# Slot count of the shared SBUF working-tile tag in a single-core GLA plus MoBA hybrid layer

A Trainium2 kernel in Tile, reviewed for correctness before it was run.

## The reference

~~~python
import math
import jax
import jax.numpy as jnp
from jax import lax
import numpy as np
D_MODEL = 1024
BATCH = 1
SEQ = 512
DEPTH = 1
GLA_HEADS = 4
GLA_DK = 128
GLA_DV = 256
GLA_RANK = 16
GLA_TAU = 16.0
GLA_CHUNK = 64
MOBA_HEADS = 8
MOBA_DH = 64
MOBA_BLOCK = 256
MOBA_TOPK = 3
MOBA_Q_CHUNK = 16
REL_BUCKETS = 32
REL_MAX_DIST = 128
D_FF = 2816
CONV_W = 3
EPS = 1e-6
N_BRANCHES = 2
NEG_INF = -1e30
GLA_QK_W = GLA_HEADS * GLA_DK
GLA_V_W = GLA_HEADS * GLA_DV
MOBA_W = MOBA_HEADS * MOBA_DH
IN_SPLITS = (GLA_QK_W, GLA_QK_W, GLA_V_W, GLA_V_W, GLA_RANK, MOBA_W, MOBA_W, MOBA_W, N_BRANCHES * D_MODEL)
D_IN = 2 * GLA_QK_W + 2 * GLA_V_W + GLA_RANK + 3 * MOBA_W + N_BRANCHES * D_MODEL
kernel_name = 'gla_moba_gated_hybrid'
def rmsnorm(x, g):
    xf = x.astype(jnp.float32)
    y = xf * lax.rsqrt(jnp.mean(xf * xf, axis=-1, keepdims=True) + EPS)
    return (y * g.astype(jnp.float32)).astype(x.dtype)
def gla_chunked(q, k, v, log_a):
    B, T, H, DK = q.shape
    DV = v.shape[-1]
    C = GLA_CHUNK
    NC = T // C
    def to_chunks(t):
        return t.astype(jnp.float32).reshape(B, NC, C, H, t.shape[-1]).transpose(0, 3, 1, 2, 4)
    q, k, v, log_a = map(to_chunks, (q, k, v, log_a))
    q = q * (DK ** -0.5)
    b = jnp.cumsum(log_a, axis=3)
    b_last = b[:, :, :, -1:, :]
    q_dec = q * jnp.exp(b)
    k_dec = k * jnp.exp(-b)
    k_to_end = k * jnp.exp(b_last - b)
    causal = jnp.tril(jnp.ones((C, C), dtype=bool))
    attn = jnp.where(causal, jnp.einsum('bhnid,bhnjd->bhnij', q_dec, k_dec), 0.0)
    o_intra = jnp.einsum('bhnij,bhnjv->bhniv', attn, v)
    def step(S, inp):
        qc, kc, vc, dec = inp
        o = jnp.einsum('bhid,bhdv->bhiv', qc, S)
        S = S * dec[..., None] + jnp.einsum('bhjd,bhjv->bhdv', kc, vc)
        return S, o
    xs = (jnp.moveaxis(q_dec, 2, 0), jnp.moveaxis(k_to_end, 2, 0), jnp.moveaxis(v, 2, 0),
          jnp.moveaxis(jnp.exp(b_last[:, :, :, 0, :]), 2, 0))
    S0 = jnp.zeros((B, H, DK, DV), jnp.float32)
    _, o_inter = lax.scan(step, S0, xs)
    o = o_intra + jnp.moveaxis(o_inter, 0, 2)
    return o.transpose(0, 2, 3, 1, 4).reshape(B, T, H, DV)
def t5_bucket(rel):
    n = jnp.maximum(rel, 0)
    max_exact = REL_BUCKETS // 2
    nf = jnp.maximum(n, 1).astype(jnp.float32)
    large = max_exact + (jnp.log(nf / max_exact) / math.log(REL_MAX_DIST / max_exact)
                         * (REL_BUCKETS - max_exact)).astype(jnp.int32)
    large = jnp.minimum(large, REL_BUCKETS - 1)
    return jnp.where(n < max_exact, n, large)
def moba_attention(q, k, v, rel_bias):
    B, T, H, DH = q.shape
    NB = -(-T // MOBA_BLOCK)
    T_pad = NB * MOBA_BLOCK
    pad = ((0, 0), (0, T_pad - T), (0, 0), (0, 0))
    q, k, v = (jnp.pad(t, pad) for t in (q, k, v))
    QC = MOBA_Q_CHUNK
    NQ = T_pad // QC
    KSEL = min(MOBA_TOPK, NB)
    KB = KSEL * MOBA_BLOCK
    scale = DH ** -0.5
    k_blocks = k.transpose(0, 2, 1, 3).reshape(B, H, NB, MOBA_BLOCK, DH)
    v_blocks = v.transpose(0, 2, 1, 3).reshape(B, H, NB, MOBA_BLOCK, DH)
    k_mean = jnp.mean(k_blocks.astype(jnp.float32), axis=3)
    bias_tab = rel_bias.T.astype(jnp.float32)
    b_idx = jnp.arange(B)[:, None, None, None]
    h_idx = jnp.arange(H)[None, :, None, None]
    k_in_blk = jnp.arange(MOBA_BLOCK)
    q_chunks = q.transpose(0, 2, 1, 3).reshape(B, H, NQ, QC, DH).transpose(2, 0, 1, 3, 4)
    def one_chunk(args):
        qc, c = args
        q_pos = c * QC + jnp.arange(QC)
        q_blk = (c * QC) // MOBA_BLOCK
        gate = jnp.einsum('bhqd,bhnd->bhqn', qc.astype(jnp.float32), k_mean)
        gate = jnp.where(jnp.arange(NB) < q_blk, gate, -jnp.inf)
        _, sel = lax.top_k(gate, KSEL)
        sel_valid = jnp.repeat(sel < q_blk, MOBA_BLOCK, axis=-1)
        k_sel = k_blocks[b_idx, h_idx, sel].reshape(B, H, QC, KB, DH)
        v_sel = v_blocks[b_idx, h_idx, sel].reshape(B, H, QC, KB, DH)
        kpos_sel = (sel[..., None] * MOBA_BLOCK + k_in_blk).reshape(B, H, QC, KB)
        logit_sel = jnp.einsum('bhqd,bhqkd->bhqk', qc, k_sel).astype(jnp.float32) * scale
        logit_sel = logit_sel + bias_tab[h_idx, t5_bucket(q_pos[:, None] - kpos_sel)]
        logit_sel = jnp.where(sel_valid, logit_sel, NEG_INF)
        k_own = lax.dynamic_index_in_dim(k_blocks, q_blk, axis=2, keepdims=False)
        v_own = lax.dynamic_index_in_dim(v_blocks, q_blk, axis=2, keepdims=False)
        kpos_own = q_blk * MOBA_BLOCK + k_in_blk
        logit_own = jnp.einsum('bhqd,bhkd->bhqk', qc, k_own).astype(jnp.float32) * scale
        logit_own = logit_own + bias_tab[:, t5_bucket(q_pos[:, None] - kpos_own[None, :])]
        logit_own = jnp.where(kpos_own[None, :] <= q_pos[:, None], logit_own, NEG_INF)
        p = jax.nn.softmax(jnp.concatenate([logit_sel, logit_own], axis=-1), axis=-1).astype(v.dtype)
        return (jnp.einsum('bhqk,bhqkd->bhqd', p[..., :KB], v_sel)
                + jnp.einsum('bhqk,bhkd->bhqd', p[..., KB:], v_own))
    o = lax.map(one_chunk, (q_chunks, jnp.arange(NQ)))
    o = o.transpose(1, 0, 3, 2, 4).reshape(B, T_pad, H * DH)
    return o[:, :T]
def causal_dwconv(u, w, b):
    out = lax.conv_general_dilated(u, w[:, None, :].astype(u.dtype), window_strides=(1,),
                                   padding=[(CONV_W - 1, 0)], dimension_numbers=('NWC', 'WIO', 'NWC'),
                                   feature_group_count=u.shape[-1])
    return out + b.astype(u.dtype)
def hybrid_layer(x, rel_bias, norm_mix, w_in, w_lr_up, b_forget, gla_out_norm, w_branch_gla,
                 w_branch_moba, w_out, norm_ffn, w_up, conv_w, conv_b, w_down):
    B, T, _ = x.shape
    h = rmsnorm(x, norm_mix)
    proj = h @ w_in
    points = [int(p) for p in np.cumsum(IN_SPLITS)[:-1]]
    qa, ka, va, ra, a_lr, qb, kb, vb, gates = jnp.split(proj, points, axis=-1)
    log_a = jax.nn.log_sigmoid((a_lr @ w_lr_up + b_forget).astype(jnp.float32)) / GLA_TAU
    oa = gla_chunked(qa.reshape(B, T, GLA_HEADS, GLA_DK), ka.reshape(B, T, GLA_HEADS, GLA_DK),
                     va.reshape(B, T, GLA_HEADS, GLA_DV), log_a.reshape(B, T, GLA_HEADS, GLA_DK))
    oa = oa * lax.rsqrt(jnp.mean(oa * oa, axis=-1, keepdims=True) + EPS)
    oa = (oa.reshape(B, T, GLA_V_W) * gla_out_norm.astype(jnp.float32)).astype(x.dtype) * jax.nn.silu(ra)
    ob = moba_attention(qb.reshape(B, T, MOBA_HEADS, MOBA_DH), kb.reshape(B, T, MOBA_HEADS, MOBA_DH),
                        vb.reshape(B, T, MOBA_HEADS, MOBA_DH), rel_bias)
    g_a, g_b = jnp.split(jax.nn.sigmoid(gates), 2, axis=-1)
    mixed = g_a * (oa @ w_branch_gla) + g_b * (ob @ w_branch_moba)
    x = x + mixed @ w_out
    h = rmsnorm(x, norm_ffn)
    u = causal_dwconv(h @ w_up, conv_w, conv_b)
    a, bval = jnp.split(u, 2, axis=-1)
    return x + (jax.nn.silu(a) * bval) @ w_down
def setup_inputs(seed: int = 0) -> dict:
    key = jax.random.key(seed)
    ks = jax.random.split(key, 16)
    def nrm(k, shape, scale):
        return jax.random.normal(k, shape, jnp.float32) * scale
    return {
        'x': nrm(ks[0], (BATCH, SEQ, D_MODEL), 1.0),
        'rel_bias': nrm(ks[1], (REL_BUCKETS, MOBA_HEADS), 0.5),
        'norm_mix': 1.0 + nrm(ks[2], (DEPTH, D_MODEL), 0.05),
        'w_in': nrm(ks[3], (DEPTH, D_MODEL, D_IN), D_MODEL ** -0.5),
        'w_lr_up': nrm(ks[4], (DEPTH, GLA_RANK, GLA_QK_W), GLA_RANK ** -0.5),
        'b_forget': 1.0 + nrm(ks[5], (DEPTH, GLA_QK_W), 0.5),
        'gla_out_norm': 1.0 + nrm(ks[6], (DEPTH, GLA_V_W), 0.05),
        'w_branch_gla': nrm(ks[7], (DEPTH, GLA_V_W, D_MODEL), GLA_V_W ** -0.5),
        'w_branch_moba': nrm(ks[8], (DEPTH, MOBA_W, D_MODEL), MOBA_W ** -0.5),
        'w_out': nrm(ks[9], (DEPTH, D_MODEL, D_MODEL), D_MODEL ** -0.5),
        'norm_ffn': 1.0 + nrm(ks[10], (DEPTH, D_MODEL), 0.05),
        'w_up': nrm(ks[11], (DEPTH, D_MODEL, 2 * D_FF), D_MODEL ** -0.5),
        'conv_w': nrm(ks[12], (DEPTH, CONV_W, 2 * D_FF), CONV_W ** -0.5),
        'conv_b': nrm(ks[13], (DEPTH, 2 * D_FF), 0.02),
        'w_down': nrm(ks[14], (DEPTH, D_FF, D_MODEL), D_FF ** -0.5),
        'norm_final': 1.0 + nrm(ks[15], (D_MODEL,), 0.05),
    }
def reference(x, rel_bias, norm_mix, w_in, w_lr_up, b_forget, gla_out_norm, w_branch_gla,
              w_branch_moba, w_out, norm_ffn, w_up, conv_w, conv_b, w_down, norm_final):
    for l in range(DEPTH):
        x = hybrid_layer(x, rel_bias, norm_mix[l], w_in[l], w_lr_up[l], b_forget[l], gla_out_norm[l],
                         w_branch_gla[l], w_branch_moba[l], w_out[l], norm_ffn[l], w_up[l], conv_w[l],
                         conv_b[l], w_down[l])
    return rmsnorm(x, norm_final)
_drawn_inputs = setup_inputs
def setup_inputs(seed=0):
    import zlib
    import numpy as np
    out = dict(_drawn_inputs(seed))
    spreads = {}
    factors = {'gla_out_norm': 3.16, 'conv_b': 4.025}
    for name, (base, spread) in spreads.items():
        noise = np.random.default_rng([zlib.crc32(name.encode()), seed]).standard_normal(out[name].shape)
        drawn = base * np.exp(spread * noise) if base else spread * noise
        out[name] = jnp.asarray(drawn.astype(out[name].dtype))
    for name, factor in factors.items():
        out[name] = (out[name] * factor).astype(out[name].dtype)
    return out
~~~

## The kernel before

This version passed the check below.

~~~python
import math
from contextlib import ExitStack
import concourse.bass as bass
import concourse.masks as masks
import concourse.mybir as mybir
F32 = mybir.dt.float32
F32R = mybir.dt.float32r
BF16 = mybir.dt.bfloat16
I32 = mybir.dt.int32
ACT = mybir.ActivationFunctionType
OP = mybir.AluOpType
P = 128
T = 512
NT = T // P
D = 1024
KD = D // P
GH, DK, DV, RANK = 4, 128, 256, 16
TAU = 16.0
MH, DH = 8, 64
FF = 2816
NF = FF // P
EPS = 1e-6
NEG = -1e30
BUCKETS, MAXDIST = 32, 128
C_QA, C_KA, C_VA, C_RA, C_LR = 0, 512, 1024, 2048, 3072
C_QB, C_KB, C_VB, C_G = 3088, 3600, 4112, 4624
V_GMIX, V_BF, V_GON, V_GFFN, V_CB, V_CW = 0, 8, 12, 20, 28, 72
V_N = V_CW + 3 * 2 * NF
N_U, N_WR, N_WS = 73, 3, 4
AHEAD, N_IDLE, LAST, GLA_STEP = 3, 36, 3, 2
TAIL = (NT - 1, 1)
def hybrid_layer(tc, xT, x_nat, vecs, rel_bias, onehot, w_qa, w_t, w_lr, w_va, w_vb, w_lr_up,
                 w_gla, w_moba, w_out, w_up, w_down, g_fin, out):
    nc = tc.nc
    with ExitStack() as ctx:
        pool = lambda *a, **k: ctx.enter_context(tc.tile_pool(*a, **k))
        cst = pool(name="cst", bufs=1)
        wp = pool(name="wp", bufs=1)
        up = pool(name="up", bufs=1)
        sp = pool(name="sp", bufs=1)
        ps = pool(name="ps", bufs=1, space=bass.MemoryType.PSUM)
        dr = pool(name="dr", bufs=1, space=bass.MemoryType.DRAM)
        def U(name, dt=F32):
            return up.tile([P, T], dt, name=name, tag="u", bufs=N_U)
        def bank(name):
            return ps.tile([P, T], F32, name=name, tag="bank", bufs=8)
        def small(name, n=4):
            return sp.tile([P, n], F32, name=name, tag=f"small{n}", bufs=16)
        def split(hi, lo, src):
            return (nc.scalar.activation(hi, src, ACT.Copy).ins,
                    nc.vector.tensor_tensor(lo, src, hi.bitcast(F32), OP.subtract).ins)
        def pair(name, src):
            h, l = U(f"{name}_h", F32R), U(f"{name}_l", F32R)
            split(h, l, src)
            return h, l
        def mm3(o, a, b, start, stop):
            (ah, al), (bh, bl) = a, b
            nc.tensor.matmul(o, ah, bh, start=start, stop=False)
            nc.tensor.matmul(o, ah, bl, start=False, stop=False)
            nc.tensor.matmul(o, al, bh, start=False, stop=stop)
        def cut(t, sl):
            return t[0][:, sl], t[1][:, sl]
        jobs = []
        def job(name, src, run, after=None):
            jobs.append([name, src, run, after or []])
        def load(j):
            name, src = jobs[j][:2]
            raw = wp.tile([P, 1024], F32, name=f"{name}_r", tag="wr", bufs=N_WR)
            hi = wp.tile([P, 1024], F32R, name=f"{name}_h", tag="wh", bufs=N_WS)
            lo = wp.tile([P, 1024], F32R, name=f"{name}_l", tag="wl", bufs=N_WS)
            nc.sync.dma_start(raw, src)
            with tc.issue_after(start[0]), tc.issue_after(start[1]):
                split(hi, lo, raw)
            jobs[j][1] = (hi, lo)
        loaded = 0
        def ahead(n):
            nonlocal loaded
            while loaded < min(n, len(jobs)):
                load(loaded)
                loaded += 1
        def stream():
            for n in range(len(jobs)):
                ahead(n + 1 + AHEAD)
                jobs[n][2](jobs[n][1])
                for step in jobs[n][3]:
                    step()
        const = nc.const_aps.tensor(1.0, (P, P), BF16)
        idle = bank("idle")
        for _ in range(N_IDLE):
            nc.tensor.matmul(idle[:, 0:P], const, const, start=True, stop=True)
        warm = small("warm")
        nc.scalar.activation(warm, const[:, 0:NT], ACT.Exp)
        vec = cst.tile([P, V_N], F32, name="vec")
        xraw, wq, hT = [], [], []
        nc.scalar.dma_start(vec[:, 0:V_CB], vecs[:, 0:V_CB])
        for k in range(KD):
            xr, wr = U(f"xr{k}"), U(f"wqr{k}")
            nc.sync.dma_start(xr, xT[k])
            for c in ([bass.ts(0, T // 2), bass.ts(1, T // 2)] if k == 0 else [slice(0, T)]):
                nc.sync.dma_start(wr[:, c], w_qa[k][:, c])
            xraw.append(xr)
            wq.append(wr)
        nc.sync.dma_start(vec[:, V_CB:], vecs[:, V_CB:])
        rb = cst.tile([BUCKETS, MH], F32, name="rb")
        nc.sync.dma_start(rb, rel_bias)
        oh = U("oh")
        nc.sync.dma_start(oh[:BUCKETS, : 2 * P], onehot)
        lr_raw = cst.tile([P, KD, RANK], F32, name="lr_raw")
        nc.sync.dma_start(lr_raw, w_lr)
        wlu = U("wlu")
        nc.sync.dma_start(wlu, w_lr_up)
        xn = {}
        for i in range(NT):
            for half in range(2):
                xn[i, half] = U(f"xn{i}{half}")
                nc.sync.dma_start(xn[i, half], x_nat[bass.ts(i, P), bass.ts(half, T)])
        wqs = []
        for k in range(KD):
            g = vec[:, V_GMIX + k : V_GMIX + k + 1]
            h, l = U(f"hh{k}", F32R), U(f"hl{k}", F32R)
            wh, wl = U(f"wqh{k}", F32R), U(f"wql{k}", F32R)
            nc.scalar.activation(h, xraw[k], ACT.Copy, scale=g)
            if k == 0:
                with tc.manual_schedule(engines={mybir.EngineType.DVE}):
                    for n in range(2):
                        c = bass.ts(n, T // 2)
                        nc.vector.tensor_copy(wh[:, c], wq[k][:, c])
                        if n == 0:
                            nc.vector.scalar_tensor_tensor(l, xraw[k], g, h.bitcast(F32), OP.mult, OP.subtract)
                        nc.vector.tensor_tensor(wl[:, c], wq[k][:, c], wh[:, c].bitcast(F32), OP.subtract)
            else:
                nc.vector.scalar_tensor_tensor(l, xraw[k], g, h.bitcast(F32), OP.mult, OP.subtract)
                start = split(wh, wl, wq[k])
            hT.append((h, l))
            wqs.append((wh, wl))
        ident = cst.tile([P, P], F32, name="ident")
        masks.make_identity(nc, ident)
        ones = cst.tile([P, 1], F32, name="ones")
        nc.gpsimd.memset(ones, 1.0)
        mhalf = cst.tile([P, NT], F32, name="mhalf")
        nc.gpsimd.memset(mhalf, -0.5)
        chain = cst.tile([P, T], F32, name="chain")
        nc.gpsimd.memset(chain, 1.0)
        nc.gpsimd.memset(chain[:, 0:T:P], 0.0)
        causal = cst.tile([P, GH, P], F32, name="causal")
        nc.gpsimd.memset(causal, 1.0)
        nc.gpsimd.affine_select(causal, causal, pattern=[[0, GH], [1, P]], compare_op=OP.is_ge, fill=0.0, base=0,
                                channel_multiplier=-1)
        def rsqrt(name, ss, n, n_cols):
            r = small(name, n_cols)
            nc.vector.tensor_scalar(r, ss, 1.0 / n, EPS, OP.mult, OP.add)
            nc.gpsimd.tensor_tensor(r, r, mhalf[:, :n_cols], OP.pow)
            return r
        def rms_col(name, sq):
            st = bank(f"{name}_st")
            for i in range(NT):
                nc.tensor.matmul(st[:, i : i + 1], sq[:, bass.ts(i, P)], ones, start=True, stop=True)
            return rsqrt(f"{name}_c", st[:, 0:NT], D, NT)
        def rms_row(name, col, row):
            b = bank(f"{name}_b")
            for i in range(NT):
                nc.tensor.matmul(b[:, bass.ts(i, P)], col[:, i : i + 1].broadcast_to([P, P]), ident,
                                 start=True, stop=True)
            nc.vector.tensor_copy(row, b)
        ss1 = small("ss1", 2 * NT)
        for i in range(NT):
            for half in range(2):
                j_ = U(f"jx{i}{half}")
                nc.scalar.activation(j_, xn[i, half], ACT.Square, accum_out=ss1[:, 2 * i + half : 2 * i + half + 1])
        qa_ps = [bank(f"qa{m}") for m in range(GH)]
        for k in range(KD):
            for m in range(GH):
                mm3(qa_ps[m], cut(wqs[k], bass.ts(m, P)), hT[k], k == 0, k == KD - 1)
        lr = cst.tile([P, KD, 2 * RANK], F32R, name="lr")
        with tc.issue_after(start[0]), tc.issue_after(start[1]):
            nc.scalar.activation(lr[:, :, 0:RANK], lr_raw, ACT.Copy)
            nc.vector.tensor_tensor(lr[:, :, RANK:], lr_raw, lr[:, :, 0:RANK].bitcast(F32), OP.subtract)
        lr_ps = bank("lr_ps")
        for k in range(KD):
            nc.tensor.matmul(lr_ps[: 2 * RANK, :], lr[:, k, :], hT[k][0], start=k == 0, stop=False)
            nc.tensor.matmul(lr_ps[: 2 * RANK, :], lr[:, k, :], hT[k][1], start=False, stop=k == KD - 1)
        rrow = cst.tile([P, T], F32, name="rrow")
        ssum = small("ssum")
        ss2v = ss1.rearrange("p (i h) -> p i h", h=2)
        nc.vector.tensor_tensor(ssum, ss2v[:, :, 0], ss2v[:, :, 1], OP.add)
        rcol = rsqrt("n1_c", ssum, D, NT)
        alr, wls = U("alr", F32R), U("wls", F32R)
        qa = {}
        def norm_row():
            rms_row("n1", rcol, rrow)
            R2 = 2 * RANK
            d = U("alr_d")
            nc.vector.tensor_tensor(d[:R2, :], lr_ps[:R2, :], rrow[:R2, :], OP.mult)
            nc.scalar.activation(alr[:R2, :], d[:R2, :], ACT.Copy)
            nc.vector.tensor_tensor(alr[R2 : 2 * R2, :], d[:R2, :], alr[:R2, :].bitcast(F32), OP.subtract)
            nc.scalar.activation(alr[2 * R2 :, :], alr[: 2 * R2, :].bitcast(F32), ACT.Copy)
            nc.scalar.activation(wls, wlu, ACT.Copy)
            nc.vector.tensor_tensor(wls[2 * R2 :, :], wlu[2 * R2 :, :], wls[2 * R2 :, :].bitcast(F32), OP.subtract)
            for m in range(GH):
                qa[m] = U(f"qaT{m}")
                nc.vector.scalar_tensor_tensor(qa[m], qa_ps[m], DK ** -0.5, rrow, OP.mult, OP.mult)
        FW = 3 * P
        fd = dr.tile([MH, P, FW], F32, name="fd")
        def bias_spread():
            bias_ps = bank("bias_ps")
            nc.tensor.matmul(bias_ps[:MH, : 2 * P], rb, oh[:BUCKETS, : 2 * P], start=True, stop=True)
            fb = cst.tile([MH, FW], F32, name="fb")
            nc.gpsimd.memset(fb, NEG)
            nc.vector.tensor_copy(fb[:, 0 : 2 * P], bias_ps[:MH, 0 : 2 * P])
            nc.gpsimd.dma_start(fd[:, 0, :], fb)
            for h in range(MH):
                nc.gpsimd.dma_start(fd[h, 1:, :], fd[h, 0:1, :].broadcast_to([P - 1, FW]))
        def t_job(name, src, tiles, nk, evac, after=None, before=None):
            def run(w):
                o = bank(name)
                for k in range(nk):
                    mm3(o, cut(w, bass.ts(k, P)), tiles[k], k == 0, k == nk - 1)
                for step in before or []:
                    step()
                evac(o)
            job(name, src, run, after)
        def n_jobs(name, w_src, evac, afters=None):
            n = KD // 2
            os_ = []
            for j in range(n):
                def run(w, j=j):
                    if j == 0:
                        os_.extend(bank(f"{name}{i}") for i in range(NT))
                    for s in range(2):
                        k = 2 * j + s
                        for i in range(NT):
                            mm3(os_[i], cut(hT[k], bass.ts(i, P)), cut(w, bass.ts(s, T)), k == 0, k == KD - 1)
                    if j == n - 1:
                        for i in range(NT):
                            evac(i, os_[i])
                job(f"{name}{j}", w_src[j], run, (afters or {}).get(j))
        qt, kt, qd, ke, dec, ex = {}, {}, {}, {}, {}, {}
        v3 = lambda t: t.rearrange("p (c i) -> p c i", c=NT)
        def decay(h):
            z = bank(f"z{h}")
            nc.tensor.matmul(z, wls[:, bass.ts(h, P)], alr, start=True, stop=True)
            bf = vec[:, V_BF + h : V_BF + h + 1]
            e, m, b = U(f"e{h}"), U(f"m{h}"), U(f"b{h}")
            nc.scalar.activation(e, z, ACT.Abs, bias=bf)
            nc.vector.tensor_scalar(m, z, bf, 0.0, OP.add, OP.min)
            nc.scalar.activation(e, e, ACT.Exp, scale=-1.0)
            nc.scalar.activation(e, e, ACT.Ln, bias=1.0)
            nc.vector.tensor_tensor(m, m, e, OP.subtract)
            nc.vector.tensor_tensor_scan(b, chain, m, 0.0, OP.mult, OP.add)
            b3 = v3(b)
            d1, d2 = U(f"d1{h}"), U(f"d2{h}")
            nc.vector.tensor_tensor(v3(d1), b3, b3[:, :, P // 2 - 1 : P // 2].broadcast_to([P, NT, P]), OP.subtract)
            nc.vector.tensor_tensor(v3(d2), b3[:, :, P - 1 : P].broadcast_to([P, NT, P]), b3, OP.subtract)
            eb, eq = U(f"eb{h}"), U(f"eq{h}")
            nc.scalar.activation(eb, b, ACT.Exp, scale=1.0 / TAU)
            nc.scalar.activation(eq, d1, ACT.Exp, scale=1.0 / TAU)
            nc.scalar.activation(d1, d1, ACT.Exp, scale=-1.0 / TAU)
            nc.scalar.activation(d2, d2, ACT.Exp, scale=1.0 / TAU)
            dc = small(f"dec{h}")
            nc.vector.tensor_copy(dc, eb[:, P - 1 : T : P])
            dec[h] = dc
            nc.vector.tensor_tensor(eq, eq, qa[h], OP.mult)
            nc.vector.tensor_tensor(eb, eb, qa[h], OP.mult)
            qt[h] = eq
            qd[h] = pair(f"qd{h}", eb)
            ex[h] = d1, d2
        kas = {}
        def ka_evac(h):
            def f(o):
                if h == 0:
                    norm_row()
                kas[h] = U(f"kaT{h}")
                nc.vector.tensor_tensor(kas[h], o, rrow, OP.mult)
            return f
        def keys(h):
            d1, d2 = ex[h]
            nc.vector.tensor_tensor(d1, d1, kas[h], OP.mult)
            nc.vector.tensor_tensor(d2, d2, kas[h], OP.mult)
            kt[h], ke[h] = d1, d2
        va = {}
        def va_evac(half):
            def f(i, o):
                h, l = U(f"vah{half}{i}", F32R), U(f"val{half}{i}", F32R)
                r = rcol[:, i : i + 1]
                nc.scalar.activation(h, o, ACT.Copy, scale=r)
                nc.vector.scalar_tensor_tensor(l, o, r, h.bitcast(F32), OP.mult, OP.subtract)
                va[half, i] = (h, l)
            return f
        S = {}
        o_n, at, kes = {}, {}, {}
        def gla_a(c):
            tc_ = bass.ts(c, P)
            a_ps = bank(f"a_ps{c}")
            for h in range(GH):
                nc.tensor.matmul(a_ps[:, bass.ts(h, P)], kt[h][:, tc_], qt[h][:, tc_], start=True, stop=True)
            a = U(f"a{c}")
            nc.gpsimd.memset(a, 0.0)
            nc.vector.copy_predicated(a, causal.rearrange("p h i -> p (h i)").bitcast(I32), a_ps)
            at[c] = pair(f"at{c}", a)
            if c < NT - 1:
                ke_ps = bank(f"ke_ps{c}")
                for h in range(GH):
                    nc.tensor.transpose(ke_ps[:, bass.ts(h, P)], ke[h][:, tc_], ident)
                kes[c] = pair(f"ke{c}", ke_ps)
        def gla_b(c):
            tc_ = bass.ts(c, P)
            val = lambda h: cut(va[h // 2, c], bass.ts(h % 2, DV))
            if c < NT - 1:
                s_ps = [bank(f"s_ps{c}{i}") for i in range(2)]
                for h in range(GH):
                    mm3(s_ps[h // 2][:, bass.ts(h % 2, DV)], cut(kes[c], bass.ts(h, P)), val(h), True, True)
                for i in range(2):
                    s = U(f"s{c}{i}")
                    if c == 0:
                        nc.vector.tensor_copy(s, s_ps[i])
                    else:
                        for hh in range(2):
                            w_ = bass.ts(hh, DV)
                            nc.vector.scalar_tensor_tensor(s[:, w_], S[c, i][0][:, w_], dec[2 * i + hh][:, c : c + 1],
                                                           s_ps[i][:, w_], OP.mult, OP.add)
                    S[c + 1, i] = (s, pair(f"s{c}{i}", s))
            o_ps = [bank(f"o_ps{c}{i}") for i in range(2)]
            for h in range(GH):
                o = o_ps[h // 2][:, bass.ts(h % 2, DV)]
                mm3(o, cut(at[c], bass.ts(h, P)), val(h), True, c == 0)
                if c > 0:
                    mm3(o, cut(qd[h], tc_), cut(S[c, h // 2][1], bass.ts(h % 2, DV)), False, True)
            ss = small(f"ss{c}")
            for h in range(GH):
                junk = sp.tile([P, DV], F32, name=f"junk{c}{h}", tag="junk", bufs=2)
                nc.scalar.activation(junk, o_ps[h // 2][:, bass.ts(h % 2, DV)], ACT.Square, accum_out=ss[:, h : h + 1])
            r = rsqrt(f"ro{c}", ss, DV, GH)
            for i in range(2):
                n_ = U(f"on{c}{i}")
                for hh in range(2):
                    nc.scalar.activation(n_[:, bass.ts(hh, DV)], o_ps[i][:, bass.ts(hh, DV)], ACT.Copy,
                                         scale=r[:, 2 * i + hh : 2 * i + hh + 1])
                o_n[c, i] = n_
        qs, ks, vb = {}, {}, {}
        def qb_evac(p):
            def f(o):
                d = U(f"qb{p}")
                nc.vector.scalar_tensor_tensor(d, o, DH ** -0.5, rrow, OP.mult, OP.mult)
                for n in range(2):
                    q = U(f"qs{p}{n}", F32R)
                    hi, lo = bass.ts(n, DH), bass.ts(1 - n, DH)
                    nc.scalar.activation(q[hi, :], d[hi, :], ACT.Copy)
                    nc.vector.tensor_tensor(q[lo, :], d[hi, :], q[hi, :].bitcast(F32), OP.subtract)
                    qs[2 * p + n] = q
            return f
        def kb_evac(p):
            def f(o):
                d = U(f"kb{p}")
                nc.vector.tensor_tensor(d, o, rrow, OP.mult)
                for n in range(2):
                    h, l = U(f"kbh{p}{n}", F32R), U(f"kbl{p}{n}", F32R)
                    own, other = bass.ts(n, DH), bass.ts(1 - n, DH)
                    nc.scalar.activation(h[own, :], d[own, :], ACT.Copy)
                    nc.scalar.activation(h[other, :], d[own, :], ACT.Copy)
                    nc.vector.tensor_tensor(l[own, :], d[own, :], h[own, :].bitcast(F32), OP.subtract)
                    nc.scalar.activation(l[other, :], l[own, :].bitcast(F32), ACT.Copy)
                    ks[2 * p + n] = (h, l)
            return f
        def vb_evac(i, o):
            r = rcol[:, i : i + 1]
            for g in range(2):
                t = U(f"vb{g}{i}", F32R)
                t4 = t.rearrange("p (h s d) -> p h s d", h=4, s=2)
                o3 = o[:, bass.ts(g, 4 * DH)].rearrange("p (h d) -> p h d", h=4)
                nc.scalar.activation(t4[:, :, 0, :], o3, ACT.Copy, scale=r)
                nc.vector.scalar_tensor_tensor(t4[:, :, 1, :], o3, r, t4[:, :, 0, :].bitcast(F32), OP.mult, OP.subtract)
                vb[g, i] = t
        lg, pt, ob, biases = {}, {}, {}, {}
        def bias_load(h):
            bias = U(f"bias{h}")
            nc.gpsimd.dma_start(bias[:, 2 * P :], bass.AP(tensor=fd.tensor, offset=fd.offset + h * P * FW + P - 1,
                                                          ap=[[FW - 1, P], [1, 2 * P]]))
            nc.gpsimd.tensor_copy(bias[:, : 2 * P], bias[:, 2 * P : 2 * P + 1].broadcast_to([P, 2 * P]))
            biases[h] = bias
        def att_a(h):
            mx, sm = small(f"mx{h}"), small(f"sm{h}")
            b3, b20, b1 = bank(f"l3_{h}"), bank(f"l20_{h}"), bank(f"l1_{h}")
            rows_ = {}
            l_ps = {3: b3, 2: b20[:, P:], 0: b20[:, :P], 1: b1}
            for i in l_ps:
                w_ = P * (i + 1)
                q = qs[h][:, bass.ts(i, P)]
                nc.tensor.matmul(l_ps[i][:, :w_], q, ks[h][0][:, :w_], start=True, stop=False)
                nc.tensor.matmul(l_ps[i][:, :w_], q, ks[h][1][:, :w_], start=False, stop=True)
            for i in l_ps:
                w_ = P * (i + 1)
                rows_[i] = U(f"lg{h}{i}")
                nc.vector.tensor_tensor_reduce(rows_[i][:, :w_], l_ps[i][:, :w_], biases[h][:, T - w_:], 1.0, -3e38,
                                               OP.add, OP.max, mx[:, i : i + 1])
            nc.vector.tensor_scalar(mx, mx, -1.0, None, OP.mult)
            for i in range(NT):
                w_ = P * (i + 1)
                nc.scalar.activation(rows_[i][:, :w_], rows_[i][:, :w_], ACT.Exp, bias=mx[:, i : i + 1],
                                     accum_out=sm[:, i : i + 1])
            nc.vector.reciprocal(sm, sm)
            for i in range(NT):
                w_ = P * (i + 1)
                nc.vector.tensor_scalar(rows_[i][:, :w_], rows_[i][:, :w_], sm[:, i : i + 1], None, OP.mult)
            lg[h] = rows_
        def att_b(h):
            pt[h] = []
            for j in range(NT):
                w_ = T - P * j
                p_ps = bank(f"p_ps{h}{j}")
                for i in range(j, NT):
                    nc.tensor.transpose(p_ps[:, bass.ts(i - j, P)], lg[h][i][:, bass.ts(j, P)], ident)
                ph, pl = U(f"ph{h}{j}", F32R), U(f"pl{h}{j}", F32R)
                split(ph[:, :w_], pl[:, :w_], p_ps[:, :w_])
                pt[h].append((ph[:, :w_], pl[:, :w_]))
        def att_c(h):
            if h % 2 == 0:
                ob[h // 2] = U(f"obh{h // 2}", F32R), U(f"obl{h // 2}", F32R)
            o = bank(f"ob_ps{h}")
            for j in range(NT):
                v = vb[h // 4, j][:, bass.ts(h % 4, P)]
                for s in range(2):
                    nc.tensor.matmul(o[:, P * j :], v, pt[h][j][s], start=j == 0 and s == 0, stop=j == NT - 1 and s == 1)
            lo = U(f"obx{h}")
            sl = bass.ts(h % 2, DH)
            oh_, ol_ = ob[h // 2]
            nc.scalar.activation(lo[sl, :], o[DH:, :], ACT.Copy)
            nc.vector.tensor_tensor(lo[sl, :], o[:DH, :], lo[sl, :], OP.add)
            split(oh_[sl, :], ol_[sl, :], lo[sl, :])
        ras, gts, oa = {}, {}, {}
        def row_evac(d, m, name):
            def f(o):
                d[m] = U(f"{name}{m}")
                nc.vector.tensor_tensor(d[m], o, rrow, OP.mult)
            return f
        def oa_fin(m):
            s = U(f"sg{m}")
            nc.scalar.activation(s, ras[m], ACT.Sigmoid)
            nc.vector.scalar_tensor_tensor(s, ras[m], vec[:, V_GON + m : V_GON + m + 1], s, OP.mult, OP.mult)
            t_ps = bank(f"oaT{m}")
            w_ = bass.ts(m % 4, P)
            for c in range(NT):
                nc.tensor.transpose(t_ps[:, bass.ts(c, P)], o_n[c, m // 4][:, w_], ident)
            nc.vector.tensor_tensor(s, t_ps, s, OP.mult)
            oa[m] = pair(f"oa{m}", s)
        mix, h2T, x2T, x2 = {}, {}, {}, {}
        NM = MH * DH // P
        def bb_job(mm, after=None):
            def run(w):
                for s in range(2):
                    m = 2 * mm + s
                    o = bank(f"bb{m}")
                    for k in range(NM):
                        mm3(o, cut(w, bass.ts(s * NM + k, P)), ob[k], k == 0, k == NM - 1)
                    g = gts[KD + m]
                    nc.scalar.activation(g, g, ACT.Sigmoid)
                    nc.vector.tensor_tensor(g, o, g, OP.mult)
            job(f"bb{mm}", w_moba[mm], run, after)
        def ba_evac(m):
            def f(o):
                g = gts[m]
                nc.scalar.activation(g, g, ACT.Sigmoid)
                nc.vector.tensor_tensor(g, o, g, OP.mult)
                nc.vector.tensor_tensor(g, g, gts[KD + m], OP.add)
                mix[m] = pair(f"mix{m}", g)
            return f
        sq2 = {}
        def x_load(m):
            x2T[m] = U(f"x2T{m}")
            nc.sync.dma_start(x2T[m], xT[m])
        def out_evac(m):
            def f(o):
                t = x2T[m]
                nc.vector.tensor_tensor(t, o, t, OP.add)
                g = vec[:, V_GFFN + m : V_GFFN + m + 1]
                h, l = U(f"h2h{m}", F32R), U(f"h2l{m}", F32R)
                nc.scalar.activation(h, t, ACT.Copy, scale=g)
                nc.vector.scalar_tensor_tensor(l, t, g, h.bitcast(F32), OP.mult, OP.subtract)
                h2T[m] = (h, l)
                s = U(f"sq2{m}")
                nc.scalar.activation(s, t, ACT.Square)
                if m == 0:
                    sq2[0] = s
                else:
                    nc.gpsimd.tensor_tensor(sq2[0], sq2[0], s, OP.add)
            return f
        row2 = cst.tile([P, T], F32, name="row2")
        def x2_back(i, half):
            t_ps = bank(f"x2_ps{i}{half}")
            for q in range(4):
                nc.tensor.transpose(t_ps[:, bass.ts(q, P)], x2T[4 * half + q][:, bass.ts(i, P)], ident)
            x2[i, half] = U(f"x2{i}{half}")
            nc.scalar.activation(x2[i, half], t_ps, ACT.Copy)
        ys, gT, first = {}, {}, {}
        def up_evac(f, half):
            def run(o):
                if f == 0 and half == 0:
                    first["col"] = rms_col("n2", sq2[0])
                    first["o"] = o
                    return
                if f == 0:
                    rms_row("n2", first["col"], row2)
                    up_tile(f, 0, first["o"])
                up_tile(f, half, o)
            return run
        def up_tile(f, half, o):
            e = half * NF + f
            y, u = U(f"y{half}_{f}"), U(f"u{half}_{f}")
            w_ = lambda j: vec[:, V_CW + 3 * e + j : V_CW + 3 * e + j + 1]
            nc.vector.tensor_tensor(u, o, row2, OP.mult)
            nc.scalar.activation(y, u, ACT.Identity, scale=w_(2), bias=vec[:, V_CB + e : V_CB + e + 1])
            nc.vector.scalar_tensor_tensor(y[:, 1:], u[:, : T - 1], w_(1), y[:, 1:], OP.mult, OP.add)
            nc.vector.scalar_tensor_tensor(y[:, 2:], u[:, : T - 2], w_(0), y[:, 2:], OP.mult, OP.add)
            ys[half] = y
            if half:
                a, b = ys[0], ys[1]
                nc.scalar.activation(a, a, ACT.Silu)
                nc.vector.tensor_tensor(a, a, b, OP.mult)
                gT[f] = pair(f"g{f}", a)
        fo, wd = {}, {}
        gf = []
        def down_mm(f, i, half, stop):
            mm3(fo[i, half], cut(gT[f], bass.ts(i, P)), cut(wd[f], bass.ts(half, T)), f == 0, stop)
        def down_job(f):
            def run(w):
                if f == 0:
                    fo.update({(i, half): bank(f"fo{i}{half}") for i in range(NT) for half in range(2)})
                    for half in range(2):
                        t = U(f"gf{half}")
                        nc.sync.dma_start(t, g_fin[bass.ts(half, T)].partition_broadcast(P))
                        gf.append(t)
                wd[f] = w
                if f < NF - LAST:
                    for i in range(NT):
                        for half in range(2):
                            down_mm(f, i, half, (i, half) == TAIL and f == NF - LAST - 1)
                if f == NF - 1:
                    for i in range(NT):
                        final(i)
            job(f"wd{f}", w_down[f], run)
        def final(i):
            s3 = small(f"s3{i}")
            m, r3 = small(f"m3{i}", 1), small(f"r3{i}", 1)
            xg = [U(f"xg{i}{half}") for half in range(2)]
            sums = []
            def add(half, sl, o):
                r = x2[i, half][:, sl]
                nc.vector.tensor_tensor(r, o, r, OP.add)
                n = len(sums)
                j_ = U(f"jf{i}{n}")
                nc.scalar.activation(j_[:, sl], r, ACT.Square, accum_out=s3[:, n : n + 1])
                sums.append(s3[:, n : n + 1])
            def gain(half, sl):
                nc.vector.tensor_tensor(xg[half][:, sl], x2[i, half][:, sl], gf[half][:, sl], OP.mult)
            def mean(n):
                if n == 0:
                    nc.vector.tensor_scalar(m, sums[0], 1.0 / D, EPS, OP.mult, OP.add)
                else:
                    nc.vector.scalar_tensor_tensor(m, sums[n], 1.0 / D, m, OP.mult, OP.add)
            last = i == NT - 1
            whole = slice(0, T)
            if last:
                nc.vector.tensor_tensor(x2[TAIL], fo[TAIL], x2[TAIL], OP.add)
                tails = [bank(f"tail{q}")[:, 0 : T // 2] for q in range(2)]
            for half in range(2):
                for f in range(NF - LAST, NF):
                    if (i, half) != TAIL:
                        down_mm(f, i, half, f == NF - 1)
            if last:
                for q in range(2):
                    c = slice(T + q * T // 2, T + (q + 1) * T // 2)
                    for f in range(NF - LAST, NF):
                        mm3(tails[q], cut(gT[f], bass.ts(i, P)), cut(wd[f], c), f == NF - LAST, f == NF - 1)
            with tc.manual_schedule(engines={mybir.EngineType.DVE}):
                add(0, whole, fo[i, 0])
                if last:
                    gain(0, whole)
                    add(1, bass.ts(0, T // 2), tails[0])
                    mean(0)
                    gain(1, bass.ts(0, T // 2))
                    add(1, bass.ts(1, T // 2), tails[1])
                    mean(1)
                    gain(1, bass.ts(1, T // 2))
                    mean(2)
                else:
                    gain(0, whole)
                    add(1, whole, fo[i, 1])
                    mean(0)
                    gain(1, whole)
                    mean(1)
            nc.gpsimd.tensor_tensor(r3, m, mhalf[:, 0:1], OP.pow)
            for half in range(2):
                o = xg[half]
                if half == 0:
                    nc.scalar.activation(o, o, ACT.Copy, scale=r3)
                else:
                    (nc.vector if last else nc.gpsimd).tensor_scalar(o, o, r3, None, OP.mult)
                nc.sync.dma_start(out[bass.ts(i, P), bass.ts(half, T)], o)
        do = lambda f, *a: (lambda: f(*a))
        for h in range(GH):
            t_job(f"ka{h}", w_t[h], hT, KD, ka_evac(h), [do(decay, h - 1), do(keys, h - 1)] if h else None)
        for half in range(2):
            n_jobs(f"va{half}", w_va[half], va_evac(half),
                   {0: [do(decay, GH - 1), do(keys, GH - 1)], 2: [bias_spread]} if half == 0 else None)
        gla = [[] for _ in range(12)]
        for c in range(NT):
            gla[GLA_STEP * c].append(do(gla_a, c))
            gla[GLA_STEP * c + 2].append(do(gla_b, c))
        gla[9].append(do(bias_load, 0))
        gla[10].append(do(bias_load, 1))
        for p in range(MH // 2):
            t_job(f"qb{p}", w_t[4 + p], hT, KD, qb_evac(p), None, gla[2 * p])
            t_job(f"kb{p}", w_t[8 + p], hT, KD, kb_evac(p), None, gla[2 * p + 1])
        n_jobs("vb", w_vb, vb_evac, {j: gla[8 + j] for j in range(NT)})
        slots = [[] for _ in range(3 * KD + 4)]
        for h in range(MH):
            a = (h * 5) // 2
            slots[a].append(do(att_a, h))
            slots[a + 2].append(do(att_b, h))
            slots[a + 3].append(do(att_c, h))
            if h + 2 < MH:
                slots[a].append(do(bias_load, h + 2))
        for m in range(KD):
            slots[20 + m // 2].append(do(oa_fin, m))
        for m in range(KD):
            t_job(f"ra{m}", w_t[12 + m], hT, KD, row_evac(ras, m, "ra"), slots[m])
        for m in range(2 * KD):
            t_job(f"g{m}", w_t[20 + m], hT, KD, row_evac(gts, m, "gt"), slots[KD + m])
        for mm in range(KD // 2):
            bb_job(mm, [])
        for m in range(KD):
            t_job(f"ba{m}", w_gla[m], oa, KD, ba_evac(m), [do(x_load, m)])
        for m in range(KD):
            t_job(f"xo{m}", w_out[m], mix, KD, out_evac(m))
        for f in range(NF):
            t_job(f"ua{f}", w_up[f], h2T, KD, up_evac(f, 0), [do(x2_back, f // 2, f % 2)] if f < 2 * NT else None)
            t_job(f"ub{f}", w_up[NF + f], h2T, KD, up_evac(f, 1))
        for f in range(NF):
            down_job(f)
        stream()
def _onehot():
    import numpy as np
    d = np.arange(2 * P - 1, -1, -1)
    exact = BUCKETS // 2
    large = exact + (np.log(np.maximum(d, 1).astype(np.float32) / exact) / math.log(MAXDIST / exact)
                     * (BUCKETS - exact)).astype(np.int32)
    bucket = np.where(d < exact, d, np.minimum(large, BUCKETS - 1))
    return (np.arange(BUCKETS)[:, None] == bucket[None, :]).astype(np.float32)
def _layout(i):
    import numpy as np
    i = {k: np.asarray(v) for k, v in i.items()}
    w_in = i["w_in"][0]
    def cols(w):
        k, m = w.shape
        return w.reshape(k // P, P, m // P, P).transpose(2, 1, 0, 3).reshape(m // P, P, k)
    def rows(w):
        k, m = w.shape
        return w.reshape(k // (2 * P), 2, P, m).transpose(0, 2, 1, 3).reshape(k // (2 * P), P, 2 * m)
    def vec(v):
        return v.reshape(-1, P).T
    onehot = _onehot()
    x = i["x"][0]
    seg = lambda a, n: w_in[:, a : a + n]
    w_t = np.concatenate([cols(seg(C_KA, 512)), cols(seg(C_QB, 512)), cols(seg(C_KB, 512)), cols(seg(C_RA, 1024)),
                          cols(seg(C_G, 2048))], axis=0)
    cw = i["conv_w"][0].reshape(3, 2 * NF, P).transpose(2, 1, 0).reshape(P, 2 * NF * 3)
    vecs = np.concatenate([vec(i["norm_mix"][0]), vec(i["b_forget"][0]), vec(i["gla_out_norm"][0]),
                           vec(i["norm_ffn"][0]), vec(i["conv_b"][0]), cw], axis=1)
    arrays = dict(
        xT=x.T.reshape(KD, P, T),
        x_nat=x,
        vecs=vecs,
        rel_bias=i["rel_bias"],
        onehot=onehot,
        w_qa=seg(C_QA, 512).reshape(KD, P, 512),
        w_t=w_t,
        w_lr=seg(C_LR, RANK).reshape(KD, P, RANK).transpose(1, 0, 2),
        w_va=np.stack([rows(seg(C_VA, 512)), rows(seg(C_VA + 512, 512))]),
        w_vb=rows(seg(C_VB, 512)),
        w_lr_up=np.concatenate([i["w_lr_up"][0]] * 8, axis=0),
        w_gla=cols(i["w_branch_gla"][0]),
        w_moba=cols(i["w_branch_moba"][0]).reshape(KD // 2, 2, P, MH * DH).transpose(0, 2, 1, 3),
        w_out=cols(i["w_out"][0]),
        w_up=cols(i["w_up"][0]),
        w_down=i["w_down"][0].reshape(NF, P, D),
        g_fin=i["norm_final"],
    )
    return {k: np.ascontiguousarray(v) for k, v in arrays.items()}
def kernel(**inputs):
    import numpy as np
    import concourse.bacc as bacc
    import concourse.tile as tile
    from concourse.bass_utils import run_bass_kernel_spmd
    nc = bacc.Bacc("TRN2", target_bir_lowering=False, num_devices=1)
    arrays = _layout(inputs)
    aps = [nc.dram_tensor(k, v.shape, mybir.dt.from_np(v.dtype), kind="ExternalInput").ap() for k, v in arrays.items()]
    out = nc.dram_tensor("out", (T, D), F32, kind="ExternalOutput").ap()
    with tile.TileContext(nc) as tc:
        hybrid_layer(tc, *aps, out)
    r = run_bass_kernel_spmd(nc, [arrays], core_ids=[0])
    return r.results[0]["out"].reshape(1, T, D)
~~~

## The change

The kernel keeps nearly all of its [128, 512] fp32 intermediates under one rotating tag, `u`, in the pool `up`. The change raises that tag's slot count so that more tiles can be live at once. Loads, hi/lo splits and evacuations can then run further ahead of the matmuls before waiting for a slot to be released. Arithmetic, layouts and instruction order in the source stay as they were.

~~~diff
--- before.py
+++ after.py
@@ -25,9 +25,9 @@
 C_QA, C_KA, C_VA, C_RA, C_LR = 0, 512, 1024, 2048, 3072
 C_QB, C_KB, C_VB, C_G = 3088, 3600, 4112, 4624
 V_GMIX, V_BF, V_GON, V_GFFN, V_CB, V_CW = 0, 8, 12, 20, 28, 72
 V_N = V_CW + 3 * 2 * NF
-N_U, N_WR, N_WS = 73, 3, 4
+N_U, N_WR, N_WS = 75, 3, 4
 AHEAD, N_IDLE, LAST, GLA_STEP = 3, 36, 3, 2
 TAIL = (NT - 1, 1)
 def hybrid_layer(tc, xT, x_nat, vecs, rel_bias, onehot, w_qa, w_t, w_lr, w_va, w_vb, w_lr_up,
                  w_gla, w_moba, w_out, w_up, w_down, g_fin, out):
~~~

## The check

The check is the build for the chip, then a run in the instruction-level simulator with its race detector on. The run must end, and the outputs must be finite and agree with the reference within bounds. The ways it can end:

A. it passes
B. a data race: two accesses to the same memory (SBUF, PSUM or DRAM) that nothing orders, a PSUM bank conflict among them
C. a semaphore race: a wait that different increments can meet, or an increment or clear that is not ordered with a wait and can change what the wait sees
D. deadlock or hang: instructions wait on each other for ever, whether the build finds the cycle, the simulator stops, or the run times out
E. NaN or inf turns up in an output or on the way
F. wrong values: finite, but they differ from the reference by more than the check allows
G. a read of memory that was never written or still holds another tile's data, or an access out of bounds
H. the build refuses the kernel: no space, an operand or instruction that the hardware rules do not allow, or a check of the builder such as low-precision accumulation
I. the chip stops the program with an error

## The review, before the run

The only edit is `N_U` from 73 to 75. It feeds `up.tile([P, T], dt, name=name, tag="u", bufs=N_U)` and nothing else. The questions are therefore space, slot reuse and any schedule change that two more slots allow.

**SBUF space, bytes per partition.** All pools are entered into one `ExitStack`, so they are all live together.
- `up`: one slot is 512 × 4 = 2048. At 73 slots this is 149504; at 75 it is 153600.
- `wp`: 1024 × 4 = 4096 per tile, with `N_WR` 3 plus `N_WS` 4 plus `N_WS` 4, so 11 tiles. That is 45056.
- `cst`, large tiles: `chain`, `causal`, `rrow` and `row2` take 2048 each, so 8192. `fb` takes 1536 and `lr` 1024.
- `cst`, the rest: `vec` is 204 × 4 = 816, `ident` 512, `lr_raw` 512, `rb` 32, `mhalf` 16 and `ones` 4. With the large tiles, `cst` comes to 12644.
- `rb` and `fb` use few partitions, but their bytes are reserved on all 128.
- `sp`: `small4` is 16 × 16 = 256, `small8` 16 × 32 = 512, `small1` 16 × 4 = 64 and `junk` 2 × 1024 = 2048. That is 2880 with no padding, or 3584 if each small slot is rounded up to 32 bytes.

Without any padding the earlier version needs 210084 and this one needs 214180. With 32-byte rounding (`vec` to 832, `ones` and `mhalf` to 32) the figures are 210848 and 214944.

The Trainium skill's SBUF page gives 224 KiB active on trn2, less 16 KiB for the DMA-descriptor scratch. About 208 KiB remains, which is 212992.

The earlier version fits with 2144 to 2908 bytes to spare. That is room for one more 2048-byte slot at most. Two more need 4096, so this version is over by 1188 bytes unpadded and 1952 with rounding.

The constants behind `nc.const_aps` can only make it worse. Counting the under-used `small8` and `small1` tags at the tiles they really create (one and eight) saves about 512 bytes unpadded, which does not close the gap. Nothing in the diff shrinks another pool in exchange.

**PSUM.** `bank` still has 8 slots of 2 KiB, which is all eight banks. `fo` takes all eight in the down projection, and `tails` reuse released ones. The change does not touch this.

**Slot deadlock.** Extra slots relax waits on `u`, and the source order of first writes does not change. The earlier version built with fewer slots, so a new cycle is unlikely.

**Races and semaphores.** There are no hand-written semaphores. Releases and waits on the `u` slots are generated from the recorded accesses. `bias_load` reads `fd` through a hand-built `bass.AP`, but that code is unchanged and passed before.

**Stale or unwritten reads.** Partial tiles such as `oh[:BUCKETS, : 2 * P]`, `alr` and `rows_[i][:, :w_]` are read only where they are written. A different slot assignment does not alter those ranges.

**Numerics.** The hi/lo splits, `start`/`stop` flags, softmax and decay expressions are identical, so a built kernel should give values equivalent to those of the earlier version.

**Least trusted place.** `N_U = 75` together with the fixed `wp`, `cst` and `sp` reservations deserves the least trust. The kernel was already within about one slot of the limit. It could pass only if the allocator offers more than 208 KiB, and no line of the kernel asks for that. The expected first failure is the builder reporting that the SBUF pools do not fit, before any simulation.

Chances: A 8%, B 1%, C 0.5%, D 2%, E 0.5%, F 0.5%, G 0.5%, H 86.5%, I 0.5%.

Forecast: H

## The result

The version was refused by the build.

~~~text
ValueError: Not enough space for pool "sp" with 3.5 kb per partition, max_allocated=0 in MemoryType.SB. There was 1.4375 kb per partition left
  Pool allocated at kernel.py:36
  line 698, in kernel: hybrid_layer(tc, *aps, out)
  line 35, in hybrid_layer: with ExitStack() as ctx:
~~~

## Why

The fault is the one changed line, `N_U, N_WR, N_WS = 75, 3, 4`. `N_U` is the `bufs` count of tag "u" in `up.tile([P, T], dt, name=name, tag="u", bufs=N_U)`. Each slot is 512 × 4 = 2048 bytes per partition, so the pool `up` grows by 4096 bytes, from 149504 to 153600. No other pool shrinks.

The SBUF pools are opened in the order `cst`, `wp`, `up`, `sp`, inside one `ExitStack`, so they are all live together. `sp` is the last of them. It is named in the message because it comes after the space is gone, not because it changed.

The message can be rebuilt from the code. With each tile rounded up to 32 bytes, `sp` needs:
- `small4`: 16 × 32 = 512
- `small8`: 16 × 32 = 512
- `small1`: 16 × 32 = 512
- `junk`: 2 × 1024 = 2048

The sum is 3584 bytes, which is the "3.5 kb per partition" of the message. This shows that every tag is charged its full `bufs`, even `small8`, from which only one tile is made.

The space left is 1.4375 kb, or 1472 bytes. The shortfall is 3584 − 1472 = 2112 bytes. Before `sp`, the pools take 153600 for `up`, 45056 for `wp` and 12704 for `cst` (rounded), which is 211360. The builder therefore had 211360 + 1472 = 212832 bytes to give. That is 160 bytes less than 208 KiB (212992).

Moving back by slots:
- At 74 slots, 3520 bytes would be left for `sp`, which is 64 bytes too few.
- At 73 slots, 5568 would be left, so `sp` fits with 1984 to spare. The earlier version did pass.

The earlier version was thus already at the most slots that fit around the other pools as written. A spare of 1984 bytes is less than one slot.

No repair is shown. The smallest one that the evidence supports is to set `N_U` back to 73. That text is the earlier version, which passed, and it cures the shortage rather than hiding it.

A gain of one slot would need 64 bytes from elsewhere. Giving `small8` a single buffer would free 480 bytes and by this arithmetic let 74 slots fit (not run). For 75 slots, 2112 bytes must be found. Cutting `small8` to one buffer and `small1` to the eight tiles it makes frees only 736, so a larger item would have to go too (not run).

The evidence does not settle what holds the 160 bytes. The constants behind `nc.const_aps` are a candidate, but no run shows it. It also does not settle whether 75 slots would have run correctly or faster had they fitted, since the build stopped first.

## On a chip

The build was refused, so no program exists to do harm on a chip. The limit does stand for real memory: the Trainium skill's SBUF page gives 224 KiB active per partition on trn2 with 16 KiB reserved for DMA-descriptor scratch, and this layout does not fit in the remainder. What would happen if the tiles were placed anyway is not shown.

## The review in hindsight

The review was right, and the step that decided it was adding up all four SBUF pools against 208 KiB instead of looking only at the pool that changed. Its rounded `sp` figure of 3584 bytes is exactly the amount in the message.

One figure was too generous: "The earlier version fits with 2144 to 2908 bytes to spare." The tool's numbers leave 1984 bytes spare at 73 slots, so not even one more slot fits. The bound drawn from that figure, one more slot at most, holds but is loose. The review kept a range of 2144 to 2908 and took the full 212992 as available. It noted that the constants behind `nc.const_aps` "can only make it worse", but subtracted nothing for them. The builder had 160 bytes less than assumed, although what holds them is not shown. Its overrun of 1952 bytes plus those 160 is the real 2112. The forecast did not depend on this, but on those figures 74 slots would have seemed to fit.

## What to carry to other kernels

When the buffer count of an SBUF tag rises, add up every SBUF pool that is live at the same time, per partition, with each tile rounded to 32 bytes and each tag charged its full `bufs`. Compare the sum with about 208 KiB on trn2, and keep some bytes back: here the builder offered 160 fewer than that. The pool named in a no-space message can be merely the last one placed, so look for the one that grew. If the spare space is close to one slot, treat the fit as open.
